# A change to a kernel

A Trainium2 kernel in raw Bass. Each change is traced through the code before it is run; then its result is given, and at the end why.

## The inputs

From the reference program:

~~~python
D_MODEL = 1024
BATCH = 1
SEQ = 1024
DEPTH = 1
CTX_LEN = 256
GRID_W = 64
D_MIX = D_MODEL
W_A = D_MIX // 4
W_B = D_MIX // 4
W_C = D_MIX // 4
W_D = D_MIX - W_A - W_B - W_C
MLSTM_HEADS = 4
MLSTM_HD = W_A // MLSTM_HEADS
MLSTM_CHUNK = 64
SGU_GROUPS = 4
SGU_GD = W_B // SGU_GROUPS
SGU_CHUNK = 128
CONV_WIDTH = 31
CONV_PAD = CONV_WIDTH // 2
S5_P = 16
S5_GROUPS = W_D // S5_P
S5_N = 64
D_FF = -(-8 * D_MODEL // (3 * 256)) * 256
ALPHA = (2 * DEPTH) ** 0.25
BETA = (8 * DEPTH) ** -0.25
LN_EPS = 1e-5
OFF_B = 4 * W_A + 4 * MLSTM_HEADS
OFF_C = OFF_B + 2 * W_B
OFF_D = OFF_C + 2 * W_C
P_IN = OFF_D + W_D
_first_inputs = first_inputs
_narrow_inputs = first_inputs
EPS = 1e-6
CONV_WIDTH_2 = 4
MIX_WIDTH = 2 * D_MODEL
ATT_HEAD_DIM = 64
ATT_WIDTH = MIX_WIDTH // 4
ATT_HEADS = ATT_WIDTH // ATT_HEAD_DIM
Q_BLOCK = 128
SSD_HEAD_DIM = 64
SSD_WIDTH = MIX_WIDTH // 2
SSD_HEADS = SSD_WIDTH // SSD_HEAD_DIM
SSD_GROUPS = 2
SSD_STATE = 128
SSD_CHUNK = 128
DT_MIN = 0.001
def setup_inputs(seed=0):
    out = dict(first_inputs(seed))
    for name, value in second_inputs(seed + 1).items():
        if name != "x":
            out[name + "_2"] = value
    return out
def setup_inputs(seed=0):
    import zlib
    import numpy as np
    out = dict(_drawn_inputs(seed))
    spreads = {}
    factors = {'s5_glu_b': 8.0,
     'norm_g_2': 6.458,
     'q_norm_g_2': 8.0,
     'k_norm_g_2': 8.0,
     'forget_b_2': 8.0,
     'ssd_conv_b_2': 64.0,
     'ssd_dt_bias_2': 2.919,
     'ssd_d_2': 200.0,
     'ssd_norm_g_2': 47.361,
     'lru_conv_b_2': 8.0,
     'lru_w_a_2': 6.585,
     'lru_b_a_2': 200.0,
     'lru_w_x_2': 3.319,
     'lru_b_x_2': 64.0}
    for name, (base, spread) in spreads.items():
        noise = np.random.default_rng([zlib.crc32(name.encode()), seed]).standard_normal(out[name].shape)
        drawn = base * np.exp(spread * noise) if base else spread * noise
        out[name] = jnp.asarray(drawn.astype(out[name].dtype))
    for name, factor in factors.items():
        out[name] = (out[name] * factor).astype(out[name].dtype)
    return out
~~~

## The kernel

This version passes the check below. Parts that the changes do not touch are left out, as marked.

~~~python
import math
from contextlib import ExitStack, contextmanager
import concourse.bass as bass
from concourse import mybir
P = 128
F32 = mybir.dt.float32
ALU = mybir.AluOpType
ACT = mybir.ActivationFunctionType
AX = mybir.AxisListType.X
PSB = 512
D = 1024
KT = D // P
T = 1024
NT = T // P
HALF = 512
# ... lines 16 to 31 left out
FT = D_FF // P
ALPHA = 2.0 ** 0.25
# ... lines 34 to 57 left out
class Arena:
    def __init__(self, tensor, size):
        self.t, self.size, self.work = tensor, size, None
    def view(self, at, *shape, parts=P):
# ... lines 62 to 70 left out
        elif len(shape) == 3:
# ... lines 72 to 164 left out
def col(S, name, i=0, n=1, parts=slice(0, P)):
    at, _ = COL[name]
# ... lines 167 to 171 left out
        self.nc, self.S, self.chunks, self.ring, self.rows = nc, S, list(range(first, last)), ring, rows
# ... lines 173 to 212 left out
        at, _ = COL["b_mod"]
# ... lines 214 to 217 left out
def stage_constants(nc, I, S):
    with memory(S) as ctx:
# ... lines 220 to 231 left out
        with block_of(nc, S) as block:
# ... lines 233 to 253 left out
            def _(act):
# ... lines 255 to 259 left out
                for b, (k, src, n0, n) in enumerate(turns):
                    if src is xtok:
                        act.wait_ge(s.turned, 3 + b + 1)
                        nc.scalar.activation(S.xT[:, k, n0 * P:(n0 + n) * P], ps[:, (3 + b) % B, 0:n * P], ACT.Copy,
                                             scale=ALPHA).then_inc(s.x_out, 1)
            @block.gpsimd
            def _(pool):
                pool.memset(S.ident, 0.0).then_inc(s.memset, 1)
                for m in (S.ones, S.t_le, S.t_ge, S.t_lt, S.t_gt):
# ... lines 269 to 340 left out
def stage_mlstm_gates(nc, I, S):
# ... lines 342 to 354 left out
    with memory(S) as ctx:
        s = semaphores(nc, S, ctx, "mg", "bias dve act exped lf sums a turned max Mt spread mb low")
# ... lines 357 to 360 left out
        with block_of(nc, S) as block:
# ... lines 362 to 365 left out
            def _(dve):
# ... lines 367 to 379 left out
                dve.wait_ge(s.sums, 1)
# ... lines 381 to 415 left out
                for d in range(2):
                    cut = slice(4 * d, 4 * d + 4)
                    here, after = mb[:, d:d + NT, cut], mb[:, 1 - d:1 - d + NT, cut]
# ... lines 419 to 421 left out
                    nc.vector.tensor_tensor(lw[:, :, cut], lw[:, :, cut], here, ALU.add)
                    c = nc.vector.tensor_tensor(ld[:, :, cut], here, after, ALU.subtract)
# ... lines 424 to 438 left out
            def _(act):
# ... lines 440 to 444 left out
                nc.scalar.activation(S.expn, S.expn, ACT.Exp, scale=-1.0).then_inc(s.exped, 1)
# ... lines 446 to 448 left out
            def _(pe):
                pe.wait_ge(s.lf, 1)
                for d in range(2):
                    cut = slice(4 * d, 4 * d + 4)
                    for tiles, own, before in ((range(NT), S.t_le if d == 0 else S.t_ge, d == 0),
# ... lines 454 to 457 left out
                        for r in tiles:
                            x, y = (r + 1, z) if before else (a, r)
                            if y > x:
                                mm = pe.matmul(b[:, x:y, cut], S.ones, lf[:, r:r + 1, cut].broadcast_to([P, y - x, 4]),
                                               start=False, stop=False, skip_group_check=True)
                mm.then_inc(s.sums, 1)
# ... lines 464 to 474 left out
                pe.matmul(pt[:, 0, 0:8 * (NT + 1)], S.ones[0:8, :], spread.rearrange("p i n -> p (i n)"),
                          start=True, stop=True).then_inc(s.mb, 1)
def stage_mlstm(nc, I, S):
# ... lines 478 to 485 left out
    W = A.view(z, 4, 4 * P)
    z += 4 * 4 * P
    sums = A.view(z, NT, 8 * V1)
# ... lines 489 to 499 left out
    with memory(S) as ctx:
# ... lines 501 to 504 left out
        with block_of(nc, S) as block:
# ... lines 506 to 616 left out
            def _(dve):
# ... lines 618 to 634 left out
                def combine(i):
                    dve.wait_ge(s.inter, i + 1)
                    v = sums[:, i, :].rearrange("p (e n v) -> p e n v", e=2, v=V1)
# ... lines 638 to 642 left out
                    v = sums[:, i, :].rearrange("p (e n) -> p e n", e=2)
# ... lines 644 to 659 left out
                o = sums.rearrange("p i (n v) -> p (i n) v", v=V1)
# ... lines 661 to 666 left out
                both = sums.rearrange("p i (e a d v) -> p i e a d v", e=2, a=2, d=2)
# ... lines 668 to 670 left out
def stage_mlstm_out(nc, I, S):
    A = S.arena
    h = S.htok
    NH = NT * HEADS
# ... lines 675 to 677 left out
    rs = A.view(WR0 + 4200, NH)
    with memory(S) as ctx:
        s = semaphores(nc, S, ctx, "mo", "dve root turned out")
        ps = psum(nc, ctx, "mo_ps", 4, PSB)
        with block_of(nc, S) as block:
            @block.vector
            def _(dve):
# ... lines 685 to 689 left out
                step(nc.vector.tensor_reduce(rs, sq, AX, ALU.add))
                nc.vector.tensor_scalar(rs, rs, 1.0 / HD, LN_EPS, ALU.mult, ALU.add).then_inc(s.root, 1)
                dve.wait_ge(s.root, 2)
                step(nc.vector.reciprocal(rs, rs))
                step(nc.vector.tensor_tensor(flat, flat, rs.unsqueeze(2).broadcast_to([P, NH, HD]), ALU.mult))
# ... lines 695 to 702 left out
            def _(act):
                act.wait_ge(s.root, 1)
                nc.scalar.activation(rs, rs, ACT.Sqrt).then_inc(s.root, 1)
# ... lines 706 to 756 left out
def stage_front(nc, I, S):
# ... lines 758 to 789 left out
    at = SV0
# ... lines 791 to 799 left out
    acc = A.view(Z0 + 8 * T, 2, T)
    tmp = A.view(X0, 2, T)
    rs = A.view(X0 + 2 * T, T)
# ... lines 803 to 808 left out
    st, mv, var = A.view(z, NT, 6), A.view(z + 48, NT, 2), A.view(z + 64, NT)
# ... lines 810 to 812 left out
    with memory(S) as ctx:
# ... lines 814 to 816 left out
        c = semaphores(nc, S, ctx, "cv", "pads taps sums centered squared var root inverse scaled")
        g = semaphores(nc, S, ctx, "sg", "root normed wT wTc mixed out turned gated")
# ... lines 819 to 822 left out
        cut = [slice(0, HALF), slice(HALF, T)]
        gated_bank = lambda q: pt[:, :] if q == 2 else pa[:, q % 3, :]
        with block_of(nc, S) as block:
# ... lines 826 to 862 left out
            def _(pe):
# ... lines 864 to 912 left out
                def conv_sums():
                    pe.wait_ge(p.tc, 8)
                    pe.wait_ge(c.taps, 2 * CONV_W)
                    for h in range(2):
                        for k in range(2):
                            mm = pe.matmul(pa[:, h, :], S.ones, acc[:, k, cut[h]], start=(k == 0), stop=(k == 1))
                        mm.then_inc(c.sums, 1)
                def conv_squares():
                    for h in range(2):
                        pe.wait_ge(c.squared, 2 * h + 2)
                        for k in range(2):
                            mm = pe.matmul(pa[:, h, :], S.ones, tmp[:, k, cut[h]], start=(k == 0), stop=(k == 1))
                        mm.then_inc(c.var, 1)
# ... lines 926 to 931 left out
                def mix_tokens():
                    pe.wait_ge(g.normed, 1)
                    pe.wait_ge(c.root, 2)
# ... lines 935 to 986 left out
            def _(act):
# ... lines 988 to 997 left out
                nc.scalar.activation(r8, x, ACT.Exp, scale=float(S5L)).then_inc(p.a_out, 1)
# ... lines 999 to 1006 left out
                for n, (_, _, rows, cols, kind, i) in enumerate(jobs):
# ... lines 1008 to 1011 left out
                    elif kind == "vg":
# ... lines 1013 to 1015 left out
                    elif kind == "s5":
                        o = nc.scalar.activation(S.u5[:, :, i, :], b.rearrange("p (g q) -> p g q", g=S5G), ACT.Copy)
                    elif kind == "s5c":
# ... lines 1019 to 1023 left out
                    if n == 3:
                        for h in range(2):
                            for k in range(2):
                                act.wait_ge(c.centered, 2 * h + k + 1)
                                nc.scalar.activation(tmp[:, k, cut[h]], acc[:, k, cut[h]], ACT.Square)\
                                    .then_inc(c.squared, 1)
                    if n == 7:
                        for h in range(2):
                            act.wait_ge(c.root, h + 1)
                            nc.scalar.activation(rs[:, cut[h]], rs[:, cut[h]], ACT.Sqrt).then_inc(c.inverse, 1)
                    if n == 16:
                        act.wait_ge(g.root, 1)
                        nc.scalar.activation(var, var, ACT.Sqrt).then_inc(g.root, 1)
# ... lines 1037 to 1042 left out
                act.wait_ge(c.scaled, 6)
                for h in range(2):
                    for k in range(2):
                        nc.scalar.activation(S.yT[:, 4 + k, cut[h]], acc[:, k, cut[h]], ACT.Silu,
                                             bias=col(S, "conv_ln_b", k), scale=col(S, "conv_ln_w", k))
            @block.vector
            def _(dve):
# ... lines 1050 to 1154 left out
                def convolution():
# ... lines 1156 to 1164 left out
                    for tap in range(CONV_W):
                        for m in range(2):
                            src = pad[:, m * ROWS:(m + 1) * ROWS, tap:tap + GRID]
                            a = acc[:, m, :].rearrange("p (r t) -> p r t", r=ROWS)
# ... lines 1169 to 1175 left out
                def conv_norm():
                    for h in range(2):
                        dve.wait_ge(c.sums, h + 1)
                        for k in range(2):
                            nc.vector.scalar_tensor_tensor(out=acc[:, k, cut[h]], in0=pa[:, h, :], scalar=-1.0 / W_MIX,
                                                           in1=acc[:, k, cut[h]], op0=ALU.mult, op1=ALU.add)\
                                .then_inc(c.centered, 1)
                    dve.wait_ge(p.spilled, 32)
                    for h in range(2):
                        dve.wait_ge(c.var, h + 1)
                        nc.vector.tensor_scalar(rs[:, cut[h]], pa[:, h, :], 1.0 / W_MIX, LN_EPS, ALU.mult, ALU.add)\
                            .then_inc(c.root, 1)
                        dve.wait_ge(c.inverse, h + 1)
                        nc.vector.reciprocal(rs[:, cut[h]], rs[:, cut[h]]).then_inc(c.scaled, 1)
                        dve.wait_ge(c.scaled, 3 * h + 1)
                        for k in range(2):
                            nc.vector.tensor_tensor(acc[:, k, cut[h]], acc[:, k, cut[h]], rs[:, cut[h]], ALU.mult)\
                                .then_inc(c.scaled, 1)
                    dve.wait_ge(c.scaled, 6)
# ... lines 1195 to 1214 left out
                def gating_norm():
# ... lines 1216 to 1224 left out
                    nc.vector.tensor_scalar(var, mv[:, :, 1], LN_EPS, None, ALU.add).then_inc(g.root, 1)
                    dve.wait_ge(g.root, 2)
                    step(nc.vector.reciprocal(var, var))
                    for i in range(NT):
                        o = nc.vector.tensor_scalar(S.sv[:, i, :], S.sv[:, i, :], mv[:, i, 0:1], var[:, i:i + 1],
# ... lines 1230 to 1451 left out
WO, IN, OUT = KT, 2 * FT, 2 * KT
FIRST = 2 * WO
PIECES = IN + OUT
LAST = FIRST + 2 * PIECES
def stage_back(nc, I, S):
    here = lambda name, at, *shape: nc.alloc_sbuf_tensor_at(name, [P, *shape], F32, offset=S.base + 4 * at)
    hid_part = rounded(nc, S, "hid_part", X0, 2, FT, HALF)
    x_old = here("x_old", X0, KT, T)
    y1_part = rounded(nc, S, "y1_part", X0 + TILE8, 2, KT, HALF)
    at = X0 + 2 * FT * HALF
    h_part = rounded(nc, S, "h_part", at, 2, KT, HALF)
    at += 2 * KT * HALF
    w_part = rounded(nc, S, "w_part", at, 2, 2, KH, P)
    at += 4 * KH * P
# ... lines 1466 to 1472 stand in the diff
    w_mix = I["w_out"].rearrange("l (k p) n -> p (l k) n", p=P)
    w_in = I["w_ffn_in"].rearrange("l (k p) n -> p (l k) n", p=P)
    w_out = I["w_ffn_out"].rearrange("l (k p) n -> p (l k) n", p=P)
    kept_in = S.kept[0].rearrange("p (k t) -> p k t", t=T)
    kept = S.kept[1].rearrange("p (k t) -> p k t", t=T)
    r = S.hT
    cut = [slice(0, HALF), slice(HALF, T)]
# ... lines 1480 to 1485 stand in the diff
        j = (n - FIRST) % PIECES
        if j < IN:
            c = j % 2 * D_FF + j // 2 * P
            return KT, w_in[:, :, c:c + P]
        j -= IN
# ... lines 1491 to 1497 stand in the diff
        pn = psum(nc, ctx, "bk_n", 2, PSB)
        with nc.Block() as block:
            @block.sync
            def _(sp):
                for n in range(LAST):
                    if n >= 2:
                        sp.wait_ge(s.lo, n - 1)
                    kt, src = piece(n)
                    sp.dma_start(w_raw[:, n % 2, 0:kt, :], src).then_inc(raw[n % 2], 16)
            @block.gpsimd
            def _(pool):
# ... lines 1509 to 1512 left out
                for half in range(2):
                    for g in range(2):
                        pool.wait_ge(s.final, KT * half + 4 * g + 4)
# ... lines 1516 to 1518 left out
                    pool.wait_ge(sent[g], 32)
            @block.tensor
            def _(pe):
                def three(bank, n, kt, moving, first, last, middle=None):
                    pe.wait_ge(s.lo, n + 1)
                    for k in range(kt):
                        if k == 4 and middle:
                            middle()
                        for j, (a, b) in enumerate(((0, 0), (0, 1), (1, 0))):
# ... lines 1528 to 1544 stand in the diff
                        if m == 0:
                            pe.wait_ge(s.y_lo, KT * (half + 1))
# ... lines 1547 to 1554 stand in the diff
                            middle = lambda: variance(0, range(6, 8))
                        three(po[:, m % 2, :], n, KT, lambda b, k: y_part[half][:, b, k, :], True, True, middle)
                        if n == 10:
                            variance(0, range(3, 6))
                for half in range(2):
                    pe.wait_ge(s.h_lo, KT * (half + 1))
                    for p in range(FT):
                        g = FT * half + p
                        if g >= 2:
                            pe.wait_ge(s.mult, g - 1)
# ... lines 1565 to 1588 stand in the diff
            def _(act):
                def y_hi(half, k):
                    nc.scalar.activation(y_part[half][:, 0, k, :], S.yT[:, k, cut[half]], ACT.Copy).then_inc(s.y_hi, 1)
                def hi(n):
                    kt, _ = piece(n)
                    act.wait_ge(raw[n % 2], 16 * (n // 2 + 1))
                    if n >= 2:
                        act.wait_ge(s.used, n - 1)
                    nc.scalar.activation(w_part[:, n % 2, 0, 0:kt, :], w_raw[:, n % 2, 0:kt, :], ACT.Copy)\
                        .then_inc(s.hi, 1)
                def squares(g, half, ks):
                    for k in ks:
                        i = KT * g + k
                        if g in (3, 5):
# ... lines 1603 to 1611 stand in the diff
                def h_hi(half, k):
                    act.wait_ge(s.scaled, KT * half + k + 1)
                    nc.scalar.activation(h_part[:, 0, k, :], r[:, k, cut[half]], ACT.Identity, bias=S.h_b[:, k:k + 1],
                                         scale=S.h_w[:, k:k + 1]).then_inc(s.h_hi, 1)
                def x(half, k):
                    act.wait_ge(s.h_lo, KT * half + k + 1)
                    nc.scalar.activation(r[:, k, cut[half]], r[:, k, cut[half]], ACT.Identity, bias=S.x_b[:, k:k + 1],
                                         scale=S.x_w[:, k:k + 1]).then_inc(s.x, 1)
                def final(half, k):
                    act.wait_ge(s.scaled, KT * (2 + half) + k + 1)
                    nc.scalar.activation(r[:, k, cut[half]], r[:, k, cut[half]], ACT.Identity, bias=col(S, "ln2_b", k),
                                         scale=col(S, "ln2_w", k)).then_inc(s.final, 1)
                def silu(half, p):
# ... lines 1625 to 1628 left out
                    nc.scalar.activation(gate[:, p % 2, :], pi[:, 2 * (p % 2), :], ACT.Silu).then_inc(s.silu, 1)
                def hid_hi(half, p):
                    act.wait_ge(s.mult, FT * half + p + 1)
                    nc.scalar.activation(hid_part[:, 0, p, :], gate[:, p % 2, :], ACT.Copy).then_inc(s.hid_hi, 1)
                def into_block_2(half, k):
                    act.wait_ge(s.scaled2, KT * half + k + 1)
                    nc.scalar.activation(S.HH[:, k, cut[half]], r[:, k, cut[half]], ACT.Copy,
                                         scale=col(S, "norm_g_2", k)).then_inc(s.hh, 1)
                for k in range(KT):
                    y_hi(0, k)
                for n in range(FIRST):
# ... lines 1640 to 1643 left out
                    if n == 9:
                        squares(0, 0, range(0, 3))
                    if n == 10:
                        squares(0, 0, range(3, 6))
                    if n == 11:
                        squares(0, 0, range(6, 8))
                    if n == 12:
                        root(0)
                    if n >= 14:
                        for k in range(4 * (n - 14), 4 * (n - 13)):
                            h_hi(0, k)
                for half in range(2):
                    base = first_of(half)
                    for p in range(FT + 1):
                        hi(base + 2 * p)
                        if p:
                            silu(half, p - 1)
# ... lines 1661 to 1669 stand in the diff
                        if half and 2 <= p < 10:
                            x(1, p - 2)
# ... lines 1672 to 1679 stand in the diff
                        hi(base + IN + 2 * m)
                        hi(base + IN + 2 * m + 1)
                        if half == 0 and 2 <= m <= 5:
                            for k in (2 * m - 4, 2 * m - 3):
                                h_hi(1, k)
                act.wait_ge(s.used, LAST)
                for k in range(KT):
                    into_block_2(0, k)
                squares(4, 1, range(KT))
                root(4)
                for k in range(KT):
                    final(1, k)
                    if k:
                        squares(5, 1, range(k - 1, k))
                squares(5, 1, range(KT - 1, KT))
                root(5)
# ... lines 1696 to 1698 left out
            def _(dve):
# ... lines 1700 to 1702 left out
                                            f32(y_part[half][:, 0, k, :]), ALU.subtract).then_inc(s.y_lo, 1)
                def lo(n):
                    kt, _ = piece(n)
                    dve.wait_ge(s.hi, n + 1)
                    nc.vector.tensor_tensor(w_part[:, n % 2, 1, 0:kt, :], w_raw[:, n % 2, 0:kt, :],
                                            f32(w_part[:, n % 2, 0, 0:kt, :]), ALU.subtract).then_inc(s.lo, 1)
                def mixed(n):
                    half, m = n // WO, n % WO
                    dve.wait_ge(s.used, n + 1)
                    dve.wait_ge(xs[half], 64)
# ... lines 1713 to 1718 stand in the diff
                        nc.vector.scalar_tensor_tensor(out=r[:, k, cut[half]], in0=pn[:, 0, :], scalar=-1.0 / D,
# ... lines 1720 to 1726 stand in the diff
                    nc.vector.reciprocal(rs, rs).then_inc(s.rs, 1)
                    dve.wait_ge(s.rs, g + 1)
                def scale(half, ks):
                    for k in ks:
                        nc.vector.tensor_tensor(r[:, k, cut[half]], r[:, k, cut[half]], rs, ALU.mult)\
                            .then_inc(s.scaled, 1)
                def scale_into_block_2(half, ks):
                    for k in ks:
                        dve.wait_ge(sent[k // 4], 16 * (half + 1))
                        dve.wait_ge(s.squared, 24 + 16 * half + k + 1)
                        nc.vector.tensor_tensor(r[:, k, cut[half]], r[:, k, cut[half]], rs, ALU.mult)\
                            .then_inc(s.scaled2, 1)
# ... lines 1739 to 1746 left out
                def mult(half, p):
                    dve.wait_ge(s.silu, FT * half + p + 1)
                    dve.wait_ge(s.used, first_of(half) + 2 * p + 2)
                    nc.vector.tensor_tensor(gate[:, p % 2, :], gate[:, p % 2, :], pi[:, 2 * (p % 2) + 1, :], ALU.mult)\
                        .then_inc(s.mult, 1)
                def hid_lo(half, p):
                    dve.wait_ge(s.hid_hi, FT * half + p + 1)
                    nc.vector.tensor_tensor(hid_part[:, 1, p, :], gate[:, p % 2, :], f32(hid_part[:, 0, p, :]),
# ... lines 1755 to 1761 left out
                def rest(half, k):
                    dve.wait_ge(s.hh, KT * half + k + 1)
# ... lines 1764 to 1766 left out
                for k in range(KT):
                    y_lo(0, k)
                for n in range(FIRST):
                    lo(n)
                    if n == 9:
                        center(0, 0, range(0, 4))
                    if n == 12:
                        root(0)
                    if n == 13:
# ... lines 1776 to 1781 stand in the diff
                    if n == 9:
                        center(0, 0, range(4, 8))
                    if n in (13, 14):
                        scale(0, range(4 * (n - 13), 4 * (n - 12)))
                    if n == 15:
                        for k in range(4):
                            h_lo(0, k)
                for half in range(2):
                    base = first_of(half)
                    for p in range(FT + 1):
                        lo(base + 2 * p)
                        if p:
                            mult(half, p - 1)
                        elif half == 0:
# ... lines 1796 to 1818 stand in the diff
                            inverse(3)
                        if half and p in (20, 21):
                            scale_into_block_2(0, range(4 * (p - 20) + 2, 4 * (p - 20) + 4))
# ... lines 1822 to 1832 stand in the diff
                root(4)
                for k in range(3, 5):
                    rest(0, k)
                inverse(4)
                scale(1, range(KT))
                for k in range(5, KT):
                    rest(0, k)
                root(5, 0, EPS)
                inverse(5)
# ... lines 1842 to 1881 left out
def stage_project_ssd(nc, I, S):
# ... lines 1883 to 1885 left out
    W = Pieces(nc, S, "sj", PJ0, 4, 1088)
# ... lines 1887 to 1901 left out
    with memory(S) as ctx:
        s = semaphores(nc, S, ctx, "sj", "r0 r1 hi lo done free taps conv zero silu in_ act exped dve adt sums ea turned"
# ... lines 1904 to 1907 left out
        with block_of(nc, S) as block:
# ... lines 1909 to 1928 left out
            def _(pe):
# ... lines 1930 to 1941 left out
                for x in range(4):
# ... lines 1943 to 1953 left out
                    if x == 1:
                        pe.wait_ge(s.adt, 1)
                        for n, m in enumerate((S.t_le, S.t_gt, S.ones)):
                            mm = pe.matmul(pt[:, 0, n * P:(n + 1) * P], m, V.adt.rearrange("p c h -> p (c h)"),
                                           start=True, stop=True)
                        mm.then_inc(s.sums, 1)
# ... lines 1960 to 1974 left out
            def _(act):
# ... lines 1976 to 1998 left out
                for x, q in enumerate(quarters):
# ... lines 2000 to 2018 left out
                    if x == 2:
                        act.wait_ge(s.sums, 1)
# ... lines 2021 to 2070 left out
def stage_lru(nc, I, S):
# ... lines 2072 to 2074 left out
    W = Pieces(nc, S, "lj", Z0 + 16 * T, 4, T)
# ... lines 2076 to 2082 left out
    with memory(S) as ctx:
        s = semaphores(nc, S, ctx, "lr", "r0 r1 hi lo done free conv taps zero bd act exped rate dve mm gates sq a th root"
# ... lines 2085 to 2088 left out
        with block_of(nc, S) as block:
# ... lines 2090 to 2106 left out
            def _(pe):
# ... lines 2108 to 2122 left out
                for n in range(16):
                    gate, m, h = n // 8, (n // 2) % 4, n % 2
# ... lines 2125 to 2128 left out
                    pe.matmul(pg[:, n % 4, :], bd[:, 4 * gate + m, :], xc[:, m, h * HALF:(h + 1) * HALF],
# ... lines 2130 to 2133 left out
            def _(act):
# ... lines 2135 to 2162 left out
                for n in range(16):
                    gate, m, h = n // 8, (n // 2) % 4, n % 2
                    act.wait_ge(s.mm, n + 1)
                    nc.scalar.activation((r, g)[gate][:, m, h * HALF:(h + 1) * HALF], pg[:, n % 4, :], ACT.Sigmoid,
                                         bias=col(S, ("lru_b_a_2", "lru_b_x_2")[gate], m)).then_inc(s.gates, 1)
# ... lines 2168 to 2170 left out
                for m in range(4):
                    nc.scalar.activation(m2[:, m, :], r[:, m, :], ACT.Tanh, scale=cl[:, m:m + 1]).then_inc(s.th, 1)
                act.wait_ge(s.th, 4)
                act.wait_ge(s.act, 2)
                for m in range(4):
                    nc.scalar.activation(r[:, m, :], r[:, m, :], ACT.Exp, scale=cl[:, m:m + 1]).then_inc(s.a, 1)
                silu_z(0)
                for m in range(4):
                    act.wait_ge(s.sq, m + 1)
                    nc.scalar.activation(m2[:, m, :], m2[:, m, :], ACT.Sqrt).then_inc(s.root, 1)
# ... lines 2181 to 2184 left out
            def _(dve):
# ... lines 2186 to 2227 left out
                for m in range(4):
                    dve.wait_ge(s.root, m + 1)
# ... lines 2230 to 2235 left out
def stage_project_att(nc, I, S):
# ... lines 2237 to 2240 left out
    W = Pieces(nc, S, "aj", VB0 + 6 * T, 4, 4 * FW)
# ... lines 2242 to 2244 left out
    rs = A.view(W.end, 2, T)
# ... lines 2246 to 2258 left out
    with memory(S) as ctx:
        s = semaphores(nc, S, ctx, "aj", "r0 r1 hi lo done free bias act exped dve logs rows one squared mean eps root")
# ... lines 2261 to 2264 left out
        with block_of(nc, S) as block:
# ... lines 2266 to 2283 left out
            def _(pe):
                def mean(m):
                    pe.wait_ge(s.squared, m + 1)
# ... lines 2287 to 2324 left out
            def _(act):
# ... lines 2326 to 2330 left out
                def root(m):
                    act.wait_ge(s.eps, m + 1)
                    nc.scalar.activation(rs[:, m % 2, :], rs[:, m % 2, :], ACT.Sqrt).then_inc(s.root, 1)
# ... lines 2334 to 2352 left out
                for m in range(12):
# ... lines 2354 to 2364 left out
                    if m < 8:
# ... lines 2366 to 2368 left out
                        nc.scalar.activation(sq, qk[:, m, :], ACT.Square).then_inc(s.squared, 1)
                    if 1 <= m <= 8:
                        root(m - 1)
            @block.vector
            def _(dve):
# ... lines 2374 to 2393 left out
                def divide(m):
                    dve.wait_ge(s.mean, m + 1)
                    nc.vector.tensor_scalar(rs[:, m % 2, :], pm[:, :, :].rearrange("p a b -> p (a b)"), EPS, None, ALU.add)\
                        .then_inc(s.eps, 1)
                    dve.wait_ge(s.root, m + 1)
                    step(nc.vector.reciprocal(rs[:, m % 2, :], rs[:, m % 2, :]))
                    g = gq if m < 4 else col(S, "k_norm_g_2")
                    step(nc.vector.scalar_tensor_tensor(out=qk[:, m, :], in0=qk[:, m, :], scalar=g, in1=rs[:, m % 2, :],
# ... lines 2402 to 2411 left out
def stage_attention(nc, I, S):
# ... lines 2413 to 2426 left out
    at = C0 + T
# ... lines 2428 to 2477 left out
    with memory(S) as ctx:
        s = semaphores(nc, S, ctx, "at", "set ct ctc rows rowsc masked scores logits m hi x turned mr soft diag exped pv"
                                         " num inv out back")
# ... lines 2481 to 2483 left out
        with block_of(nc, S) as block:
# ... lines 2485 to 2489 left out
            def _(pe):
# ... lines 2491 to 2505 left out
                for n, kind, u in order:
# ... lines 2507 to 2516 left out
                    elif kind == "max":
# ... lines 2518 to 2529 left out
                    elif kind == "turn":
# ... lines 2531 to 2555 left out
            def _(act):
# ... lines 2557 to 2568 left out
                for n, kind, u in order:
# ... lines 2570 to 2576 left out
                    elif kind == "turn":
# ... lines 2578 to 2581 left out
                    elif kind == "soft":
# ... lines 2583 to 2597 left out
            def _(pool):
                pool.memset(ones_r[:, :].bitcast(F32), 1.0).then_inc(s.set, 1)
                def gate(n):
# ... lines 2601 to 2604 left out
                for n, kind, u in order:
# ... lines 2606 to 2614 left out
                    elif kind == "turn" and n >= 2:
                        gate(n - 2)
                gate(H - 2)
                gate(H - 1)
            @block.vector
            def _(dve):
# ... lines 2621 to 2630 left out
                for n, kind, u in order:
# ... lines 2632 to 2659 left out
                    elif kind == "soft":
# ... lines 2661 to 2671 left out
def stage_ssd(nc, I, S):
# ... lines 2673 to 2680 left out
    at = XC0
# ... lines 2682 to 2691 left out
    with memory(S) as ctx:
        s = semaphores(nc, S, ctx, "ss", "dve sent R G gm seg E M xdt xds Y off st_mm st upd y_ok sq ms root"
# ... lines 2694 to 2697 left out
        with block_of(nc, S) as block:
# ... lines 2699 to 2705 left out
            def _(act):
                for c in range(NC):
# ... lines 2708 to 2715 left out
                    for g in range(2):
                        nc.scalar.activation(y2[:, g * HALF:(g + 1) * HALF], yy[:, g * HALF:(g + 1) * HALF],
                                             ACT.Square, accum_out=ms[:, g:g + 1]).then_inc(s.sq, 1)
                    act.wait_ge(s.ms, c + 1)
                    nc.scalar.activation(ms, ms, ACT.Sqrt).then_inc(s.root, 1)
# ... lines 2721 to 2783 left out
            def _(dve):
# ... lines 2785 to 2794 left out
                for c in range(NC):
# ... lines 2796 to 2829 left out
                    dve.wait_ge(s.root, c + 1)
# ... lines 2831 to 2836 left out
def stage_out(nc, I, S):
# ... lines 2838 to 2841 left out
    W = Pieces(nc, S, "fo", Z0 + 16 * T, 2, 2 * T)
# ... lines 2843 to 2963 left out
    S.xT = A.view(X0, KT, T)
    S.ctxT = A.view(C0, KT, TC)
    S.z = A.view(Z0, Z_TILES, T)
    S.kct = A.view(KC0, NTC, W_MIX)
    S.vt = A.view(VT0, (NT + NTC) * HEADS, HD + 1)
    S.gates = A.view(GT0, NT + NTC, 16)
    S.sv = A.view(SV0, NT, W_MIX)
    S.u5 = A.view(U50, S5G, S5L, S5P)
    S.u5c = A.view(U5C0, S5G, S5L, S5P)
    S.htok = A.view(Z0 + 10 * T, NT * HEADS, HD).rearrange("p (i h) d -> p i h d", h=HEADS)
    S.crow = A.view(C0, T)[0:ATT_H, :]
def build(nc, I, out, upto=99, dumps=()):
    used_semaphores[0] = 0
    with ExitStack() as ctx:
        S = Views()
        S.group = None
        S.base = -(-nc.sbuf_base // 32) * 32
        arena = ctx.enter_context(nc.sbuf_tensor("arena", [P, X0], F32))
        A = S.arena = Arena(arena, SIZE)
        S.ident, S.ones, S.mean, S.t_le, S.t_ge, S.t_lt, S.t_gt, S.blk = (
            A.view(m, P) for m in (M_IDENT, M_ONES, M_MEAN, M_TLE, M_TGE, M_TLT, M_TGT, M_BLK))
        S.cols = A.view(M_COLS, N_COLS)
        S.mod = A.view(M_MOD, 48, 2)
        S.cs = A.view(M_CS, KT, 2)
        S.sc1 = A.view(M_SC1, KT, 2)
        S.sc2 = A.view(M_SC2, KT)
        S.x_w, S.x_b, S.h_w, S.h_b = (A.view(M_WX + 8 * i, KT) for i in range(4))
        S.hT = A.view(H0, KT, T)
        S.yT = S.hT
        S.a = A.view(M_SMALL, NT + NTC, 8)
        S.expn = A.view(M_SMALL + 80, NT, 8)
        S.u = A.view(M_SMALL + 144, NT + NTC, 8)
        S.w_in = A.view(M_SMALL + 224, NT, 8).rearrange("p i (e a d) -> p i e a d", e=2, a=2)
        S.floor = A.view(M_SMALL + 288, NT, 8).rearrange("p i (e a d) -> p i e a d", e=2, a=2)
        S.decay = A.view(M_SMALL + 352, NT, 4)
        S.M = [A.view(H0 + d * T, T)[0:8, :] for d in range(2)]
        S.out = out
        S.kept = [nc.dram_tensor(f"kept_{i}", (P, TILE8), F32, kind="Internal").ap() for i in range(2)]
        S.spill = nc.dram_tensor("spilled", (P, 10752), F32, kind="Internal").ap()
        S.kept_mix = [nc.dram_tensor(f"kept_mix_{i}", (P, k * T), F32, kind="Internal").ap() for i, k in enumerate((8, 4))]
        S.HH = rounded(nc, S, "hh", X0, KT, T)
        S.HL = rounded(nc, S, "hl", H0, KT, T)
        S.H2 = (S.HH, S.HL)
# ... lines 3007 to 3040 left out
~~~

## The check

Each version is built for the chip and then run in the instruction-level simulator with its race detector on. The run must end, and the outputs must be finite and agree with the reference within bounds. A version can fail by a data race, a semaphore race, a deadlock, NaN or inf, wrong values, a read of memory that it has not written, or a refusal by the build. The simulator fills memory that was never written with NaN and refuses most reads of bytes that still belong to an earlier tile.

## Change 1, to the kernel above

~~~diff
--- before.py
+++ after.py
@@ -1466,7 +1466,8 @@
     w_raw = here("w_raw", at, 2, KH, P)
     at += 2 * KH * P
     gate = here("gate", at, 2, HALF)
-    square = here("square", at + 2 * HALF, 3, HALF)
+    square = here("square", at + 2 * HALF, 2, HALF)
+    acc = here("acc", at + 4 * HALF, HALF)[:, :]
     rs = here("rs", at + 5 * HALF, HALF)[:, :]
     t_lo = square
     assert at + 6 * HALF <= SIZE
@@ -1480,6 +1481,8 @@
     f32 = lambda v: v.bitcast(F32)
     y_part = (h_part, y1_part)
     first_of = lambda half: FIRST + PIECES * half
+    SUM_ACC, VAR_ACC = (0, 7, 21, 42), (None, 14, 28, 35)
+    VAR_MM = (0, 8, 9, 10, 11, 19, 27)
     def piece(n):
         if n < FIRST:
             return KT, w_mix[:, :, n % KT * P:(n % KT + 1) * P]
@@ -1491,7 +1494,7 @@
         return KH, w_out[:, j % 2 * KH:(j % 2 + 1) * KH, j // 2 * P:(j // 2 + 1) * P]
     with ExitStack() as ctx:
         s = semaphores(nc, S, ctx, "bk", "x0 x1 raw0 raw1 hi lo used y_hi y_lo out h_hi t h_lo x silu mult hid_hi hid_lo"
-                                         " sums centered squared var root sqrt rs scaled final sent0 sent1 scaled2 hh")
+                                         " acc sums centered squared var root sqrt rs scaled final sent0 sent1 scaled2 hh")
         raw, xs, sent = (s.raw0, s.raw1), (s.x0, s.x1), (s.sent0, s.sent1)
         pi = psum(nc, ctx, "bk_in", 4, PSB)
         po = psum(nc, ctx, "bk_out", 2, PSB)
@@ -1528,17 +1531,21 @@
                             mm = pe.matmul(bank, w_part[:, n % 2, a, k, :], moving(b, k),
                                            start=(first and k == 0 and j == 0), stop=(last and k == kt - 1 and j == 2))
                     mm.then_inc(s.used, 1)
-                def sum_of(half, k, out):
-                    pe.wait_ge(s.out, out)
-                    mm = pe.matmul(pn[:, 0, :], S.ones, r[:, k, cut[half]], start=(k == 0), stop=(k == KT - 1))
-                    if k == KT - 1:
-                        mm.then_inc(s.sums, 1)
+                def sum_of(e):
+                    pe.wait_ge(s.acc, SUM_ACC[e] + 7)
+                    pe.matmul(pn[:, 0, :], S.ones, acc, start=True, stop=True).then_inc(s.sums, 1)
+                def sum_of_last():
+                    pe.wait_ge(s.acc, SUM_ACC[3] + 6)
+                    pe.matmul(pn[:, 0, :], S.ones, acc, start=True, stop=False)
                 def variance(g, ks, bank=1):
                     for k in ks:
                         i = KT * g + k
                         pe.wait_ge(s.squared, i + 1)
-                        pe.matmul(pn[:, bank, :], S.ones, square[:, i % 3, :], start=(k == 0), stop=(k == KT - 1))\
+                        pe.matmul(pn[:, bank, :], S.ones, square[:, i % 2, :], start=(k == 0), stop=(k == KT - 1))\
                             .then_inc(s.var, 1)
+                def variance_of(g, bank=1):
+                    pe.wait_ge(s.acc, VAR_ACC[g] + 7)
+                    pe.matmul(pn[:, bank, :], S.ones, acc, start=True, stop=True).then_inc(s.var, 1)
                 for half in range(2):
                     for m in range(WO):
                         n = WO * half + m
@@ -1547,8 +1554,8 @@
                         if n >= 2:
                             pe.wait_ge(s.out, n - 1)
                         middle = None
-                        if 1 <= n <= KT:
-                            middle = lambda: sum_of(0, n - 1, n)
+                        if n == KT:
+                            middle = lambda: sum_of(0)
                         if n == 10:
                             middle = lambda: variance(0, range(0, 3))
                         if n == 11:
@@ -1565,24 +1572,24 @@
                         for j in range(2):
                             three(pi[:, 2 * (p % 2) + j, :], first_of(half) + 2 * p + j, KT,
                                   lambda b, k: h_part[:, b, k, :], True, True)
-                        if p == 1:
-                            for k in range(KT):
-                                sum_of(1 - half, k, 2 * WO + KT * half)
-                        if 4 <= p <= 6:
-                            variance(1 + half, range(3 * p - 12, min(3 * p - 9, KT)))
-                        if half and 14 <= p <= 16:
-                            variance(3, range(3 * p - 42, min(3 * p - 39, KT)), 0)
+                        if p == 2:
+                            sum_of(1 + half)
+                        if p == 8:
+                            variance_of(1 + half)
+                        if half and p == 17:
+                            variance_of(3, 0)
                     pe.wait_ge(s.hid_lo, FT * (half + 1))
                     for m in range(KT):
                         o = 2 * WO + KT * half + m
                         pe.wait_ge(s.out, o - 1)
                         for j in range(2):
                             middle = None
-                            if half and m and j == 0:
-                                middle = lambda: sum_of(1, m - 1, o)
+                            if half and m == KT - 1 and j == 1:
+                                middle = sum_of_last
                             three(po[:, m % 2, :], first_of(half) + IN + 2 * m + j, KH,
                                   lambda b, k: hid_part[:, b, j * KH + k, :], j == 0, j == 1, middle)
-                sum_of(1, KT - 1, 2 * WO + 2 * KT)
+                pe.wait_ge(s.out, 2 * WO + 2 * KT)
+                pe.matmul(pn[:, 0, :], S.ones, r[:, KT - 1, cut[1]], start=False, stop=True).then_inc(s.sums, 1)
                 variance(4, range(KT))
                 variance(5, range(KT), 0)
             @block.scalar
@@ -1603,9 +1610,11 @@
                             act.wait_ge(s.final, KT * half + k + 1)
                         else:
                             act.wait_ge(s.centered, KT * (g if g < 4 else 3) + k + 1)
-                        if i >= 3:
-                            act.wait_ge(s.var, i - 2)
-                        nc.scalar.activation(square[:, i % 3, :], r[:, k, cut[half]], ACT.Square).then_inc(s.squared, 1)
+                        if k >= 2 and g in (0, 4, 5):
+                            act.wait_ge(s.var, VAR_MM[g] + k - 1)
+                        elif k >= 2:
+                            act.wait_ge(s.acc, VAR_ACC[g] + max(k - 2, 1))
+                        nc.scalar.activation(square[:, i % 2, :], r[:, k, cut[half]], ACT.Square).then_inc(s.squared, 1)
                 def root(g):
                     act.wait_ge(s.root, g + 1)
                     nc.scalar.activation(rs, rs, ACT.Sqrt).then_inc(s.sqrt, 1)
@@ -1661,9 +1670,9 @@
                         hi(base + 2 * p + 1)
                         if p:
                             hid_hi(half, p - 1)
-                        if 4 <= p <= 6:
-                            squares(1 + half, 1 - half, range(3 * p - 12, min(3 * p - 9, KT)))
-                        if p == 8:
+                        if 4 <= p <= 7:
+                            squares(1 + half, 1 - half, range(2 * p - 8, 2 * p - 6))
+                        if p == 9:
                             root(1 + half)
                         if half == 0 and 12 <= p < 20:
                             x(0, p - 12)
@@ -1672,8 +1681,8 @@
                         if half and 12 <= p <= 13:
                             for k in range(4 * (p - 12), 4 * (p - 11)):
                                 final(0, k)
-                        if half and 14 <= p <= 16:
-                            squares(3, 0, range(3 * p - 42, min(3 * p - 39, KT)))
+                        if half and 14 <= p <= 17:
+                            squares(3, 0, range(2 * p - 28, 2 * p - 26))
                         if half and p == 18:
                             root(3)
                     for m in range(1, KT):
@@ -1713,6 +1722,21 @@
                     nc.vector.scalar_tensor_tensor(out=r[:, m, cut[half]], in0=po[:, m % 2, :],
                                                    scalar=S.mod[:, m + 16, 0:1], in1=x_old[:, m, cut[half]],
                                                    op0=ALU.mult, op1=ALU.add).then_inc(s.out, 1)
+                def add_features(e, half, k):
+                    dve.wait_ge(s.out, KT * e + k + 1)
+                    if k > 1:
+                        dve.wait_ge(s.acc, SUM_ACC[e] + k - 1)
+                    nc.vector.tensor_tensor(acc, r[:, 0, cut[half]] if k == 1 else acc, r[:, k, cut[half]], ALU.add)\
+                        .then_inc(s.acc, 1)
+                def add_squares(g, ks):
+                    for k in ks:
+                        i = KT * g + k
+                        dve.wait_ge(s.squared, i + 1)
+                        if k > 1:
+                            dve.wait_ge(s.acc, VAR_ACC[g] + k - 1)
+                        if k:
+                            nc.vector.tensor_tensor(acc, square[:, 0, :] if k == 1 else acc, square[:, i % 2, :],
+                                                    ALU.add).then_inc(s.acc, 1)
                 def center(e, half, ks):
                     dve.wait_ge(s.sums, e + 1)
                     for k in ks:
@@ -1720,7 +1744,7 @@
                                                        in1=r[:, k, cut[half]], op0=ALU.mult, op1=ALU.add)\
                             .then_inc(s.centered, 1)
                 def root(g, bank=1, eps=LN_EPS):
-                    dve.wait_ge(s.var, KT * (g + 1))
+                    dve.wait_ge(s.var, VAR_MM[g + 1])
                     nc.vector.tensor_scalar(rs, pn[:, bank, :], 1.0 / D, eps, ALU.mult, ALU.add).then_inc(s.root, 1)
                 def inverse(g):
                     dve.wait_ge(s.sqrt, g + 1)
@@ -1776,6 +1800,8 @@
                         inverse(0)
                     if n:
                         mixed(n - 1)
+                    if 2 <= n <= KT:
+                        add_features(0, 0, n - 1)
                     if 1 <= n <= 4:
                         for k in (2 * n - 2, 2 * n - 1):
                             y_lo(1, k)
@@ -1796,23 +1822,33 @@
                             mixed(FIRST - 1)
                             for k in range(4, KT):
                                 h_lo(0, k)
+                        if half == 0 and p == 1:
+                            for k in range(1, 5):
+                                add_features(1, 1, k)
                         if p == 3:
                             center(1 + half, 1 - half, range(0, 4))
-                        if p in (10, 11):
-                            scale(1 - half, range(4 * (p - 10), 4 * (p - 10) + 2))
+                        if p in (11, 12):
+                            scale(1 - half, range(4 * (p - 11), 4 * (p - 11) + 2))
                         if half and p in (20, 21):
                             scale_into_block_2(0, range(4 * (p - 20), 4 * (p - 20) + 2))
                         lo(base + 2 * p + 1)
                         if p:
                             hid_lo(half, p - 1)
+                        if half == 0 and p == 1:
+                            for k in range(5, KT):
+                                add_features(1, 1, k)
                         if p == 3:
                             center(1 + half, 1 - half, range(4, 8))
-                        if p == 8:
+                        if 4 <= p <= 7:
+                            add_squares(1 + half, range(2 * p - 8, 2 * p - 6))
+                        if half and 14 <= p <= 17:
+                            add_squares(3, range(2 * p - 28, 2 * p - 26))
+                        if p == 9:
                             root(1 + half)
-                        if p == 9:
+                        if p == 10:
                             inverse(1 + half)
-                        if p in (10, 11):
-                            scale(1 - half, range(4 * (p - 10) + 2, 4 * (p - 10) + 4))
+                        if p in (11, 12):
+                            scale(1 - half, range(4 * (p - 11) + 2, 4 * (p - 11) + 4))
                         if half and p == 18:
                             root(3, 0, EPS)
                         if half and p == 19:
@@ -1822,11 +1858,15 @@
                     for m in range(1, KT):
                         lo(base + IN + 2 * m)
                         out(half, m - 1)
+                        if m > 1:
+                            add_features(2 + half, half, m - 1)
                         lo(base + IN + 2 * m + 1)
                         if half == 0 and 2 <= m <= 5:
                             for k in (2 * m - 4, 2 * m - 3):
                                 h_lo(1, k)
                     out(half, KT - 1)
+                    if half == 0:
+                        add_features(2, 0, KT - 1)
                 center(3, 1, range(KT))
                 for k in range(3):
                     rest(0, k)
~~~

### Trace

1. The diff in order.
 - Hunk 1: `square` goes from 3 to 2 slots of 512; new `acc` takes the freed slot, and `t_lo` still aliases `square`.
 - Hunk 2: adds the tables `SUM_ACC`, `VAR_ACC` and `VAR_MM`.
 - Hunk 3: adds semaphore `acc`.
 - Hunk 4: PE gets `sum_of(e)`, `sum_of_last`, a `variance` on `i % 2`, and `variance_of`.
 - Hunk 5: the sum over half 0 moves to the middle of n = 8.
 - Hunk 6: PE gets one matmul per sum or variance in the FFN loops (p = 2, 8, 17), and the last sum is split in two.
 - Hunk 7: new waits before ACT writes `square`.
 - Hunks 8 and 9: ACT squares in pairs at p = 4..7 and 14..17, with the root at p = 9.
 - Hunk 10: DVE gets `add_features` and `add_squares`.
 - Hunks 11 to 14: `root` waits on `VAR_MM`, and the DVE loops are rescheduled.

2. Space. `square` covers at+2·HALF to at+4·HALF, `acc` at+4·HALF to at+5·HALF, and `rs` at+5·HALF to at+6·HALF. The assert on `at + 6 * HALF` is unchanged, so nothing overlaps. The index that `h_lo` uses on `t_lo` stands in lines left out and is not judged.

3. Counts of `s.acc`.
 - `add_features(0)` gives 1..7, e=1 gives 8..14, and variance 1 gives 15..21.
 - e=2 gives 22..28, variance 2 gives 29..35, and variance 3 gives 36..42.
 - e=3 gives 43..48, since k stops at 6.
 These match `SUM_ACC = (0, 7, 21, 42)` and `VAR_ACC = (None, 14, 28, 35)`. Only DVE increments the semaphore, so no foreign increment can meet a wait.

4. Can a new k = 1 add overwrite `acc` while PE still reads it?
 - Before e=1, DVE has passed `center(0)`, which waits for sums 1.
 - Before variance 1, `center(1)` waits for sums 2.
 - Before e=2, `root(1)` waits for var 9, which is `VAR_MM[2]`.
 - Before variance 2, `center(2)` waits for sums 3.
 - Before variance 3, `root(2)` waits for var 10.
 - Before e=3, `root(3)` waits for var 11.
 Each of these PE increments is attached to the matmul that reads `acc`, so the write after the read is ordered every time.

5. Increments of `s.var`: 8 for g=0, one each for g=1, 2 and 3, then 8 and 8. That is 8, 9, 10, 11, 19, 27, as in `VAR_MM`. In `squares`, g=0 and k=2 refill slot 0, which variance matmul k=0 reads; the wait is `VAR_MM[0] + 2 - 1` = 1, the right amount. For g=1, k=2 and k=3 wait for `VAR_ACC[1] + 1` = 15, after the add that reads both slots; k=4 waits for 16. As amounts, these waits protect the data.

6. Can the wait of step 5 be met at the place where ACT issues it? ACT at n = 9 runs `squares(0, 0, range(0, 3))`, so k = 0, 1, 2.
 - The old code had three slots and `if i >= 3:`, so these three squares waited on no variance.
 - Now k = 2 executes `act.wait_ge(s.var, 1)`.
 - The first increment of `s.var` comes from PE's `variance(0, range(0, 3))`. The printed code sets it as `middle` at `if n == 10:`, so it runs inside `three(..., 10, ...)` at its k == 4.
 - `three` begins with `pe.wait_ge(s.lo, n + 1)`, which is `s.lo` >= 11.
 - The eleventh `lo` increment comes from `lo(10)`, where DVE first does `dve.wait_ge(s.hi, 11)`.
 - The eleventh `hi` increment comes from `hi(10)` on ACT.

7. Is `hi(10)` issued by ACT before `squares` at n = 9? Lines 1640 to 1643, at the head of that loop body, are left out. The printed frame settles the numbering. Only `y_hi(0, k)` precedes `for n in range(FIRST):`, and the loop after it starts with `hi(base + 2 * p)`, which is `hi(16)`. The 16 trips therefore supply `hi(0)` to `hi(15)`. A one-piece lookahead would need an extra `hi` before the loop or a double one at its first trip, and would then issue one fewer at the end. Nothing printed shows that. With one `hi(n)` per trip, `hi(10)` lies in trip 10, behind the squares of trip 9 in ACT's program.

8. The cycle:
 - ACT, in trip 9 at k=2, waits for var 1.
 - PE, at the entry of `three` for n=10, waits for lo 11.
 - DVE, in `lo(10)`, waits for hi 11.
 - ACT would issue `hi(10)` only after its wait.
 Could an earlier PE instruction raise `s.var`? `variance_of` and the other `variance` calls come after n = 10 in PE's program, so none does. Could ACT pass its own blocked instruction? The Trainium skill's PSUM page states that ScalarE's queue is strict FIFO, and its TensorE page confines reordering to PE pulling LDWEIGHTS ahead. ACT therefore stays there.

9. Does execution reach that point? `center(0, 0, ...)` in DVE's trip 9 needs sums 1. That comes from `sum_of(0)` in the middle of n = 8, which waits for acc 7. DVE issues `add_features(0, 0, 7)` in trip 8 after `mixed(7)`, which needs only used 8 from PE's n = 7. PE then gets through n = 8 and n = 9, `lo(9)` being done before the center. Centered reaches 3, so ACT squares k = 0 and 1 and meets the wait at k = 2. DVE finishes trip 9 and stops in `lo(10)`; PE stops at n = 10.

10. The remaining places. At p = 4..7, DVE's adds for a pair follow `hid_lo(p-1)`, and ACT's next pair one trip later waits only for adds already due: p=6 needs acc 17 for k=5, which DVE gives at p=5. `variance_of(1)` at p=8 needs acc 21 from p=7, and `root(1)` at p=9 needs var 9; both can be met. `final(0, 0..3)` at p=12 needs scaled 20, which DVE supplies at p=11. `sum_of_last` at m=7, j=1 needs acc 48, and DVE issues that add before the `lo` that lets j=1 begin. These places close.

11. Weighing. Accumulator ordering, counts, banks and space hold on the printed lines. The third square of group 0 now waits for a variance matmul that sits behind a weight piece ACT itself has yet to issue. The cycle does not depend on timing. The left-out head of the ACT loop leaves a small doubt, since a lookahead there would break the cycle, and the left-out `t_lo` index leaves another. The forecast is a hang at n = 9 and 10 of the back stage.

Verdict before the run: it deadlocks (chance of passing: 6 in 100).

### Result

The version deadlocked.

~~~text
DeadlockException: Deadlock detected!
simulate(): machine quiescent with 42 timeline(s) still parked — deadlock:
  core 0 I-3754: parked on SemWait { wait: SyncWait { sync_type: semaphore, id: 227, ant_name: Some("bk_lo"), wait_mode: sem_ge_imm, wait_value: Some(11), wait_reg: None }, receive_overhead_ns: 0 }
  core 0 I-4012: parked on SemWait { wait: SyncWait { sync_type: semaphore, id: 249, ant_name: Some("bk_final"), wait_mode: sem_ge_imm, wait_value: Some(4), wait_reg: None }, receive_overhead_ns: 8 }
  core 0 I-4287: parked on SemWait { wait: SyncWait { sync_type: semaphore, id: 227, ant_name: Some("bk_lo"), wait_mode: sem_ge_imm, wait_value: Some(11), wait_reg: None }, receive_overhead_ns: 29 }
~~~

## Trying a fix

Steps 6 and 8 found this fault. `bk_lo` at 11 is the wait PE meets for piece 10; the `bk_final` 4 wait is Pool's, downstream; ACT's `s.var` wait lies outside the cut list. The third square must follow `hi(10)`, so it moves to trip 10.

~~~diff
--- before.py
+++ after.py
@@ -1652,7 +1652,7 @@
                             y_hi(1, k)
                     if n == 9:
-                        squares(0, 0, range(0, 3))
+                        squares(0, 0, range(0, 2))
                     if n == 10:
-                        squares(0, 0, range(3, 6))
+                        squares(0, 0, range(2, 6))
                     if n == 11:
                         squares(0, 0, range(6, 8))
~~~

Trip 9 now fills only the two free slots. In trip 10, k = 2, 3 and 4 wait for var 1 to 3 from the middle of n = 10, and k = 5 for var 4 after that piece; PE reaches both without `hi(11)`. Squares 6 and 7 need var 5 and 6, also due then. Counts and space stay as they are. The left-out loop head and the `t_lo` index leave a modest risk. Chance of passing: 87 in 100.

The patched version passed the check.

The run confirms that the hang is gone and no race shows; the patched version was not run on a chip. The patch cures the fault and keeps the two slots, giving up the third square's lead: it is now issued after `hi(10)`, and PE waits for it inside n = 10. "The third square must follow `hi(10)`" is too strong: issuing `variance` for k = 0 after `three` of n = 9 should free slot 0 too. No other place needs mending.

## Why change 1 failed

An engine must not wait for an event that depends on its own later instruction; the rule follows from the code's waits and program order. Before the change, three slots and `if i >= 3:` protected these lines: the squares of trip 9 each had a free slot, and the first reuse came in trip 10, behind that trip's weight piece. The PSUM page makes ScalarE's queue strict FIFO, so a chip would hang too (not run).

The trace in hindsight. The forecast was right, and by the real cause. Steps 6 to 8 decided it.

One detail in step 9 is false: `mixed(7)` "needs only used 8". The code also has `dve.wait_ge(xs[half], 64)`, here on `s.x0`. It changes nothing in the cycle.

Step 7 rested on the left-out head of the ACT loop and inferred one `hi(n)` per trip. The waits for lo 11 and the passing patched version fit that: with a lookahead, `hi(10)` would have come before the blocked wait and `lo(10)` could have run. The left-out `t_lo` index was not read, but the patched version keeps that alias and passed.

To carry over. When a change adds a wait, moves one or makes it ask for more, as here by removing a buffer slot, find where in the producer's program the awaited increment stands, and check that neither it nor anything before it depends on a later instruction of the waiting engine.
